# A change to a kernel

A Trainium2 kernel in raw Bass. Each change is traced through the code before it is run; then its result is given, and at the end why.

## The inputs

From the reference program:

~~~python
D_MODEL = 1024
BATCH = 1
SEQ = 1024
DEPTH = 1
EXPAND = 2
D_INNER = EXPAND * D_MODEL
D_CONV = D_INNER // 2
D_RET = D_INNER - D_CONV
RET_HEADS = 4
RET_QK_DIM = 256
RET_V_DIM = D_RET // RET_HEADS
CONV_WIDTH = 31
CHUNK = 128
ROPE_BASE = 10000.0
NORM_EPS = 1e-6
N_IN = 3 * D_CONV + 2 * RET_HEADS * RET_QK_DIM + 2 * D_RET
_first_inputs = first_inputs
_narrow_inputs = first_inputs
CHUNK_2 = 64
D_MIX = D_MODEL
HEAD_DIM = 64
GROUP_W = D_MIX // 4
A_GROUPS = GROUP_W // HEAD_DIM
A_BLOCK = 128
B_HEADS = GROUP_W // HEAD_DIM
B_PREV_CHUNKS = 8
B_BAND = (B_PREV_CHUNKS + 1) * CHUNK_2
REL_CLIP = 128
C_HEADS = GROUP_W // HEAD_DIM
IDX_HEADS = 8
IDX_DIM = 64
TOPK_MAX = 256
Q_BLOCK = 128
T5_BUCKETS = 32
T5_MAX_DIST = 128
N_MEM = 256
M_HEADS = GROUP_W // HEAD_DIM
DEEPNORM_ALPHA = (2 * DEPTH) ** 0.25
DEEPNORM_BETA = (8 * DEPTH) ** -0.25
LN_EPS = 1e-5
D_IN = sum(SPLITS)
_first_inputs_2 = second_inputs
_narrow_inputs_2 = second_inputs
CHUNK_3 = 64
D_FF = 2816
def setup_inputs(seed=0):
    out = dict(first_inputs(seed))
    for name, value in second_inputs(seed + 1).items():
        if name != "x":
            out[name + "_2"] = value
    for name, value in third_inputs(seed + 2).items():
        if name != "x":
            out[name + "_3"] = value
    return out
def setup_inputs(seed=0):
    import zlib
    import numpy as np
    out = dict(_drawn_inputs(seed))
    spreads = {}
    factors = {}
    for name, (base, spread) in spreads.items():
        noise = np.random.default_rng([zlib.crc32(name.encode()), seed]).standard_normal(out[name].shape)
        drawn = base * np.exp(spread * noise) if base else spread * noise
        out[name] = __import__('jax').numpy.asarray(drawn.astype(out[name].dtype))
    for name, factor in factors.items():
        out[name] = (out[name] * factor).astype(out[name].dtype)
    return out
~~~

## The kernel

This version passes the check below. Parts that the changes do not touch are left out, as marked.

~~~python
from contextlib import ExitStack
import numpy as np
import concourse.bass as bass
from concourse import mybir
F32 = mybir.dt.float32
F32R = mybir.dt.float32r
I32 = mybir.dt.int32
ACT = mybir.ActivationFunctionType
ALU = mybir.AluOpType
AXX = mybir.AxisListType.X
P = 128
S = 1024
D = 1024
KT = D // P
TT = S // P
HALF = 512
CONV_W = 31
PAD = CONV_W - 1
HEADS = 4
RET_DK = 256
NEG = -1.0e30
LOWEST = -3.0e38
TOPK = 256
BAND = 640
MEM = 256
D_FF = 2816
FT = D_FF // P
# ... lines 28 to 32 left out
COL = {}
# ... lines 34 to 42 left out
class Count:
    def __init__(self, eng, sem):
        self.eng, self.sem, self.n = eng, sem, 0
    def then(self, ins):
        self.n += 1
        ins.then_inc(self.sem, 1)
        self.eng.wait_ge(self.sem, self.n)
    def mark(self, ins):
        self.n += 1
        ins.then_inc(self.sem, 1)
    def settle(self):
        self.eng.wait_ge(self.sem, self.n)
def bcast(ap, offset, n, reps=P):
    return bass.AP(ap.tensor, offset, [[0, reps], [1, n]])
def build(nc, a, out):
    top = ExitStack()
    held = []
    def sem(name):
        held.append(nc.alloc_semaphore(name))
        return held[-1]
# ... lines 63 to 66 left out
    def at(kb, name, shape, dt=F32):
        size = 4 * int(np.prod(shape[1:]))
        assert kb * 1024 + size <= 206 * 1024, (name, kb, size)
        return nc.alloc_sbuf_tensor_at(name, shape, dt, offset=17 * 1024 + int(kb * 1024))
    with top:
        cols = at(0, "cols", [P, N_COLS])
        ident = at(2.5, "ident", [P, P])
# ... lines 74 to 79 left out
        pair = [top.enter_context(nc.psum_tensor(f"pair{i}", [P, 2, HALF], F32)) for i in range(4)]
# ... lines 81 to 83 left out
        def flat(pr):
            return pr[:, :, :].rearrange("p a b -> p (a b)")
# ... lines 86 to 117 left out
            def _(sp):
                sp.dma_start(cols[:], a["cols"]).then_inc(consts_in, 16)
                sp.dma_start(ident[:], a["ident"]).then_inc(consts_in, 16)
                sp.dma_start(adab[:], bcast(a["ada_b"], 0, 3 * D)).then_inc(consts_in, 16)
                for k in range(KT):
                    if k >= 3:
                        sp.wait_ge(ada_used, k - 2)
                    sp.dma_start(ada[:, k % 3, :], a["ada_w"][k * P:(k + 1) * P, :]).then_inc(ada_in[k % 3], 16)
                first_tiles(sp, a["w_conv"], 0, glu_w)
# ... lines 127 to 235 left out
        def products(bank, w, x, k, n_k, first=True, last=True):
# ... lines 237 to 491 left out
        rs = at(205.375, "rs", [P, 4, HEADS])
        qk_in = [sem(f"qk_in{s}") for s in range(2)]
        ret_in, gate_in, sc_mm, sc_ok = sem("ret_in"), sem("gate_in"), sem("sc_mm"), sem("sc_ok")
        kt_mm, kd_ok, o_mm, st_mm, st_ok = sem("kt_mm"), sem("kd_ok"), sem("o_mm"), sem("st_mm"), sem("st_ok")
        var_ok, rstd_ok, on_ok, ot_mm, ot_ok, gated = (sem("var_ok"), sem("rstd_ok"), sem("on_ok"), sem("ot_mm"),
                                                       sem("ot_ok"), sem("gated"))
# ... lines 498 to 520 left out
                def transposes(c):
                    pe.wait_ge(on_ok, HEADS * (c + 1))
                    if c:
                        pe.wait_ge(ot_ok, KT * c)
                    for j in range(KT):
                        last = nc.tensor.transpose(pair[0][:, j // 4, j % 4 * P:(j % 4 + 1) * P],
                                                   onorm[:, j // 2, j % 2 * P:(j % 2 + 1) * P], ident[:])
                    last.then_inc(ot_mm, 1)
# ... lines 529 to 628 left out
            def _(pool):
                for c in range(TT):
                    pool.wait_ge(ot_ok, KT * (c + 1))
                    pool.wait_ge(gate_in, 16 * (c + 1))
                    y = yrT[:, :, c * P:(c + 1) * P]
                    nc.gpsimd.tensor_tensor(y, y, gate_c[:], ALU.mult).then_inc(gated, 1)
# ... lines 635 to 648 left out
        with nc.Block() as block:
            @block.sync
            def _(sp):
                load_tiles(sp, a["conv_pw"], 2, KT - 2, pw_w, pw_split, 2)
            @block.gpsimd
            def _(pool):
                pool.sem_inc(pw_split, 2)
                split_tiles(pool, pw_parts, KT, pw_w, pw_hi, pw_split, pw_mm, 0)
# ... lines 657 to 680 left out
            def _(act):
# ... lines 682 to 688 left out
                for k in range(KT):
                    act.wait_ge(scaled_ok, k + 1)
                    nc.scalar.activation(cT[:, k, :], cT[:, k, :], ACT.Silu, bias=col("conv_ln_b", k),
                                         scale=col("conv_ln_g", k)).then_inc(act_ok, 1)
# ... lines 693 to 723 left out
        def project_out(tag, lhs, w_tile, w_order, w_loads, res_src, xt, tmp, small, g_bc, b_bc, g_src, b_src, dst,
                        hT=None, alpha=None, bias=None, first_norm=None,
                        prefetch=None, early=None):
# ... lines 727 to 730 left out
            norm_in, norm_sd, h_ok, tr_mm, tr_ok, h_out = (sem(tag + "_var"), sem(tag + "_sd"), sem(tag + "_h"),
                                                           sem(tag + "_tr"), sem(tag + "_trok"), sem(tag + "_hout"))
            own, rms_sq, lo_ok = sem(tag + "_dve"), sem(tag + "_sq"), sem(tag + "_lo")
# ... lines 734 to 759 left out
                    def transposes(t):
                        pe.wait_ge(h_ok, t + 1)
                        if t:
                            pe.wait_ge(lo_ok if parts else tr_ok, t)
                        for k in range(KT):
                            last = nc.tensor.transpose(pair[2][:, k // 4, k % 4 * P:(k % 4 + 1) * P],
                                                       xt[:, t % ring, k * P:(k + 1) * P], ident[:])
                        last.then_inc(tr_mm, 1)
# ... lines 768 to 856 left out
        h2 = nc.dram_tensor("h2", (S, D), F32, kind="Internal").ap()
# ... lines 858 to 864 left out
        project_out("out1", lambda k, t: (ycT if k < KT else yrT)[:, k % KT, t * P:(t + 1) * P],
                    lambda k: w_out_sb[:, k, :], range(2 * KT),
                    [(w_out_sb[:, k:k + 2, :], a["w_out"][:, k:k + 2, :], k) for k in range(0, 2 * KT, 2)], a["x"], xt1, tmp1, small1, lg_bc, lb_bc, a["ln_in_g"], a["ln_in_b"],
                    h2, hT=h2T, first_norm=(gate_bc, fg_bc, a["final_g"]),
                    prefetch=lambda sp: first_tiles(sp, a["w_ch2"], T2["iq"][0], ix_w))
# ... lines 870 to 872 left out
        vm = at(43, "vm", [P, 2, MEM])
# ... lines 874 to 877 left out
        chT = at(84, "chT", [P, 25, S])
# ... lines 879 to 884 left out
        SC_AT = {t: sum((u + 1) * P for u in range(2, t)) for t in range(2, TT)}
# ... lines 886 to 897 left out
        groups = [("a_u", 2, ACT.Gelu_apprx_tanh, 1.0), ("a_g", 2, ACT.Silu, 1.0), ("bq", 2, ACT.Identity, 0.125),
# ... lines 899 to 903 left out
        with nc.Block() as block:
            @block.sync
            def _(sp):
                load_tiles(sp, a["w_ch2"], chan("iq", 2), 2, ix_w, ix_mm, 2)
                sp.wait_ge(ix_mm, 5)
                sp.dma_start(wt[:, 0, :, :], a["w_ch2"][chan("ik"), :, :].rearrange("p (k c) -> p k c", k=KT))\
                    .then_inc(ix_w[0], 16)
                load_tiles(sp, a["w_ch2"], 0, 16, p2_w, p2_mm, 0)
                load_tiles(sp, a["w_ch2"], 20, 4, p2_w, p2_mm, 16)
            @block.gpsimd
            def _(pool):
                pool.dma_start(w_row[:], a["w_row2"][:, :, NR:N_R2]).then_inc(row_in, 16)
                pool.dma_start(b_row[:], a["b_row2"]).then_inc(row_in, 16)
                pool.dma_start(mem_sb[:], a["mem"].rearrange("(m p) d -> p m d", p=P)).then_inc(mem_in, 16)
                pool.dma_start(w_km[:], a["w_km"].rearrange("o p k -> p o k")).then_inc(mem_in, 16)
                pool.dma_start(w_vm[:], a["w_vm"]).then_inc(mem_in, 16)
                pool.wait_ge(row_mm, TT)
                pool.dma_start(w_row[:], a["w_row2"][:, :, 0:NR]).then_inc(row2_in, 16)
                pool.wait_ge(row2_in, 16)
            @block.tensor
            def _(pe):
# ... lines 925 to 939 left out
                pe.sem_inc(ix_mm, 2)
# ... lines 941 to 949 left out
                pe.sem_inc(p2_mm, 2)
# ... lines 951 to 986 left out
            def _(act):
                def row_evacuation(step, n):
                    for t in range(TT):
                        j = step * TT + t
                        act.wait_ge(row_mm, j + 1)
                        nc.scalar.activation(row2[:, t, n * NR:(n + 1) * NR], pair[2 + j % 4 // 2][:, j % 2, 0:NR],
                                             ACT.Copy).then_inc(row_ok, 1)
                act.sem_inc(ix_out, 2)
                act.wait_ge(bq_ok, 1)
                for i in range(5):
                    o = chan("iq", i) if i < 4 else chan("ik")
                    act.wait_ge(ix_mm, i + 3)
                    nc.scalar.activation(chT[:, o, :], flat(pair[i % 2]), ACT.Identity, bias=col("b_in_2", o),
                                         scale=0.125 if i < 4 else 1.0).then_inc(ix_out, 1)
                row_evacuation(0, 1)
                for n, (t, g) in enumerate(logits):
# ... lines 1003 to 1006 left out
                    nc.scalar.activation(relu[:, n % 2, 0:w], flat(pair[n % 4])[:, 0:w], ACT.Relu).then_inc(relu_ok, 1)
                row_evacuation(1, 0)
                for m in range(2):
                    act.wait_ge(memT_mm, m + 1)
                    nc.scalar.activation(memT[:, :, m * P:(m + 1) * P],
                                         flat(pair[m]).rearrange("p (k s) -> p k s", s=P), ACT.Copy).then_inc(memT_ok, 1)
                for i in range(4):
                    act.wait_ge(kv_mm, i + 1)
                    nc.scalar.activation((kmT if i < 2 else vm)[:, i % 2, :], pair[2 + i // 2][:, i % 2, 0:MEM],
                                         ACT.Copy).then_inc(kv_ok, 1)
                act.wait_ge(acc_ok, len(logits))
                act.sem_inc(p2_out, 2)
                n = 0
                for name, count, func, scale in groups:
                    for i in range(count):
                        o = chan(name, i)
                        act.wait_ge(p2_mm, n + 3)
                        nc.scalar.activation(chT[:, o, :], flat(pair[n % 2]), func, bias=col("b_in_2", o),
                                             scale=scale).then_inc(p2_out, 1)
                        n += 1
            @block.vector
            def _(dve):
# ... lines 1029 to 1035 left out
                for n, (t, g) in enumerate(logits):
                    w = (t + 1) * P
                    sc = choice[:, SC_AT[t]:SC_AT[t] + w]
# ... lines 1039 to 1042 left out
                    else:
                        dve.wait_ge(acc_ok, n)
                        nc.vector.scalar_tensor_tensor(sc, relu[:, n % 2, 0:w], iws[:, t, g:g + 1], sc, ALU.mult,
                                                       ALU.add).then_inc(acc_ok, 1)
# ... lines 1047 to 1052 left out
                for t in range(2, TT, 2):
                    pairs = [(topv[:, 8 * i:8 * i + 8], choice[:, SC_AT[t + i]:SC_AT[t + i] + (t + i + 1) * P])
                             for i in range(2)]
                    for n in range(TOPK // 8):
                        for best, sc in pairs:
                            if n:
                                dve.wait_ge(top_step, done - 1)
                            nc.vector.max(best, sc).then_inc(top_step, 1)
                            done += 1
                        for best, sc in pairs:
                            dve.wait_ge(top_step, done - 1)
                            nc.vector.match_replace(out=sc, in_to_replace=best, in_values=sc,
                                                    imm_value=LOWEST).then_inc(top_step, 1)
                            done += 1
                    for _, sc in pairs:
                        dve.wait_ge(top_step, done - 1)
                        nc.vector.tensor_scalar(sc, sc, LOWEST, NEG, ALU.is_gt, ALU.mult).then_inc(top_step, 1)
                        done += 1
        mixedT = at(52, "mixedT", [P, KT, S])
# ... lines 1072 to 1081 left out
        with nc.Block() as block:
            @block.sync
            def _(sp):
                sp.dma_start(wsT[:], a["a_wsT"]).then_inc(a_in, 16)
                sp.dma_start(a_g_bc[:], bcast(a["a_ln_g"], 0, MEM)).then_inc(a_in, 16)
                sp.dma_start(a_b_bc[:], bcast(a["a_ln_b"], 0, MEM)).then_inc(a_in, 16)
                sp.dma_start(a_row[:], a["a_bs"]).then_inc(a_in, 16)
            @block.scalar
            def _(act):
                nc.scalar.activation(row2[:, :, 0:MEM], row2[:, :, 0:MEM], ACT.Gelu_apprx_tanh).then_inc(a_gelu, 1)
                act.wait_ge(a_mv, 1)
                nc.scalar.activation(sda, mva[:, :, 1], ACT.Sqrt, bias=eps5[:]).then_inc(a_sd, 1)
            @block.vector
            def _(dve):
                chain = Count(dve, a_own)
# ... lines 1097 to 1099 left out
                for t in range(TT):
                    chain.mark(nc.vector.bn_stats(st6a[:, t, :], row2[:, t, 0:MEM]))
                chain.settle()
# ... lines 1103 to 1106 left out
                for t in range(TT):
                    chain.mark(nc.vector.scalar_tensor_tensor(row2[:, t, 0:MEM], row2[:, t, 0:MEM], mva[:, t, 0:1],
                                                              a_g_bc[:], ALU.subtract, ALU.mult))
                dve.wait_ge(a_sd, 1)
                chain.mark(nc.vector.reciprocal(rva, sda))
                chain.settle()
                for t in range(TT):
                    nc.vector.scalar_tensor_tensor(row2[:, t, 0:MEM], row2[:, t, 0:MEM], rva[:, t:t + 1], a_b_bc[:],
                                                   ALU.mult, ALU.add).then_inc(a_v_ok, 1)
                for c in range(2):
                    dve.wait_ge(a_mm, TT * (c + 1))
                    chain.then(nc.vector.tensor_tensor(mixedT[:, c, :], flat(pair[c]), chT[:, chan("a_u", c), :],
                                                       ALU.mult))
                    chain.then(nc.vector.tensor_tensor(mixedT[:, c, :], mixedT[:, c, :], chT[:, chan("a_g", c), :],
                                                       ALU.mult))
            @block.tensor
            def _(pe):
                pe.wait_ge(ws_ok, 1)
                for c in range(2):
                    for t in range(TT):
                        pe.wait_ge(a_v_ok, t + 1)
                        for i in range(2):
                            g = 2 * c + i
                            o = pair[c][64 * i:64 * i + 64, t // 4, t % 4 * P:(t % 4 + 1) * P]
                            nc.tensor.matmul(o, ones_row[:, 0:64], a_row[:, g * P:(g + 1) * P], start=True, stop=False)
# ... lines 1132 to 1303 stand in the diff
            return a["w_i3"][:, n, :]
# ... lines 1305 to 1312 stand in the diff
                    prefetch=lambda sp: load_rows(sp, w_i, 0, 2, p3_w, None), early=(wo2_early, 32))
        clear_semaphores(keep=p3_w)
        p3 = at(16, "p3", [P, 2 * KT, S])
        masks = at(80, "masks", [P, LEVELS + 1, P], I32)
        vi = at(116, "vi", [P, TT, HALF])
        p3_parts = (at(156.5, "p3_hi", [P, 2, KT, P], F32R), at(164.5, "p3_lo", [P, 2, KT, P], F32R))
        win = [at(148 + 4.125 * i, f"win{i}", [P, S + 16]) for i in range(2)]
        pool_inv = at(15, "pool_inv", [P, 4, 16])
        pool_w = at(13, "pool_w", [P, 4, P])
        lbs = at(4.25, "lbs", [P, 8, 4])
        p3_mm, p3_out, p3_hi, p3_split, i_mm, i_out = sem("p3_mm"), sem("p3_out"), sem("p3_hi_ok"), sem("p3_split"), sem("i_mm"), sem("i_out")
        c3_in, win_step, lb_dve, lb_act = sem("c3_in"), sem("win_step"), sem("lb_dve"), sem("lb_act")
        with nc.Block() as block:
            @block.sync
            def _(sp):
                load_rows(sp, w_i, 2, KT, p3_w, p3_split)
                load_tiles(sp, a["w_ch3"], 0, 2 * KT, p3_w, p3_split, KT)
            @block.gpsimd
            def _(pool):
                pool.dma_start(masks[:], a["levels"]).then_inc(c3_in, 16)
                pool.dma_start(pool_inv[:], a["pool_inv"]).then_inc(c3_in, 16)
                pool.dma_start(pool_w[:], a["pool_w"]).then_inc(c3_in, 16)
                pool.sem_inc(p3_split, 2)
                split_rows(pool, p3_parts, KT, p3_w, p3_hi, p3_split, p3_mm)
                split_tiles(pool, p3_parts, 2 * KT, p3_w, p3_hi, p3_split, p3_mm, KT)
                pool.wait_ge(c3_in, 48)
            @block.tensor
            def _(pe):
                pe.sem_inc(p3_mm, 2)
                multiply_rows(pe, p3_parts, h3T, KT, p3_split, p3_mm, i_mm, i_out)
                pe.wait_ge(i_out, 4)
                multiply_split(pe, p3_parts, h3T, 2 * KT, p3_split, p3_mm, p3_out, KT, 0)
            @block.scalar
            def _(act):
                act.sem_inc(p3_out, 2)
                for t in range(TT):
                    act.wait_ge(i_mm, t + 1)
                    nc.scalar.activation(vi[:, t, :], pair[t // 2][:, t % 2, :], ACT.Copy).then_inc(i_out, 1)
                act.wait_ge(lb_dve, 4)
                nc.scalar.activation(lbs[:, 1:3, :], lbs[:, 1:3, :], ACT.Exp).then_inc(lb_act, 1)
                for n, func in ((0, ACT.Copy), (1, ACT.Silu), (2, ACT.Sigmoid), (3, ACT.Silu)):
                    with act.Fori(0, 2) as i:
                        for s in range(2):
                            act.wait_ge(p3_mm, i * 2 + (KT + 4 * n + s + 3))
                            nc.scalar.activation(p3[:, bass.ds(i * 2 + (4 * n + s), 1), :], flat(pair[s]),
                                                 func).then_inc(p3_out, 1)
            @block.vector
            def _(dve):
                own = Count(dve, lb_dve)
                lb0, lb1 = col("hgrn_lb")[:, 0:4], col("hgrn_lb")[:, 4:8]
                own.then(nc.vector.tensor_tensor(lbs[:, 0, :], lb0, lb1, ALU.max))
                own.then(nc.vector.tensor_tensor(lbs[:, 1, :], lb0, lbs[:, 0, :], ALU.subtract))
                own.then(nc.vector.tensor_tensor(lbs[:, 2, :], lb1, lbs[:, 0, :], ALU.subtract))
                own.then(nc.vector.memset(win[0][:, 0:16], 0.0))
                own.then(nc.vector.memset(win[1][:, 0:16], 0.0))
                dve.wait_ge(lb_act, 1)
                own.then(nc.vector.tensor_tensor(lbs[:, 3, :], lbs[:, 1, :], lbs[:, 2, :], ALU.add))
                own.then(nc.vector.reciprocal(lbs[:, 4, :], lbs[:, 3, :]))
                own.then(nc.vector.tensor_tensor(lbs[:, 5, :], lbs[:, 1, :], lbs[:, 4, :], ALU.mult))
                own.then(nc.vector.tensor_scalar(lbs[:, 6, :], lbs[:, 5, :], -1.0, 1.0, ALU.mult, ALU.add))
                step = Count(dve, win_step)
                dve.wait_ge(c3_in, 48)
                for g, w in enumerate(POOL_WINDOWS):
# ... lines 1376 to 1379 left out
                    while m < w:
                        step.then(nc.vector.tensor_tensor(win[1 - i][:, 16:], win[i][:, 16:],
                                                          win[i][:, 16 - m:16 + S - m], ALU.add))
# ... lines 1383 to 1397 left out
        items = [(h, kind) for h in range(HEADS) for kind in kinds]
# ... lines 1399 to 1408 left out
        with nc.Block() as block:
# ... lines 1410 to 1425 left out
            def _(act):
                for h in range(HEADS):
                    f = p3[:, FT3 + h, :]
                    act.wait_ge(pre_dve, 3 + 2 * (h + 1))
                    nc.scalar.activation(f, f, ACT.Ln).then_inc(pre_act, 1)
                for g in range(4):
                    act.wait_ge(pool_mm, g + 1)
                    nc.scalar.activation(y3T[:, g, :], flat(pair[g]), ACT.Copy, scale=col("pool_scale", g)).then_inc(pool_ok, 1)
            @block.tensor
            def _(pe):
                for g in range(4):
                    for h in range(2):
                        last = nc.tensor.matmul(pair[g][:, h, :], pool_w[:, g, :], p3[:, g, h * HALF:(h + 1) * HALF],
                                                start=True, stop=True)
                    last.then_inc(pool_mm, 1)
        with nc.Block() as block:
            @block.vector
            def _(dve):
                def merge(n):
# ... lines 1445 to 1451 left out
                    m_ = masks[:, lev:lev + 1, :].broadcast_to([P, TT, P])
                    nc.vector.copy_predicated(score[:, h, :].rearrange("p (c s) -> p c s", s=P), m_,
                                              flat(pair[n % 4]).rearrange("p (c s) -> p c s", s=P)).then_inc(merged, 1)
# ... lines 1455 to 1482 left out
            def _(pool):
                for n, (h, kind) in enumerate(items):
                    if not has_diff(kind):
                        continue
                    pool.wait_ge(exp_ok, upto(n, has_exp))
                    if n >= 2 and upto(n - 2, has_mm):
                        pool.wait_ge(lv_mm, upto(n - 2, has_mm))
                    nc.gpsimd.tensor_tensor(ke[:, n % 2, :], kT3[:, h, :], dec_e[:, n % 2, :], ALU.mult).then_inc(ke_ok, 1)
            @block.scalar
            def _(act):
                def rows(n):
                    h, kind = items[n]
                    if kind == "end":
                        act.wait_ge(lv_mm, upto(n, has_mm))
                        nc.scalar.activation(kd_rows[:, h, :], flat(pair[n % 4]), ACT.Copy).then_inc(rows_ok, 1)
                for n in range(len(items) + 2):
                    if n < len(items):
                        h, kind = items[n]
                        e = dec_e[:, n % 2, :]
                        if has_diff(kind):
# ... lines 1503 to 1505 left out
                            nc.scalar.activation(e, e, ACT.Exp, scale=-1.0).then_inc(exp_ok, 1)
                        elif kind == "start":
# ... lines 1508 to 1510 left out
                            nc.scalar.activation(e, p3[:, FT3 + h, :], ACT.Exp).then_inc(exp_ok, 1)
# ... lines 1512 to 1514 left out
            def _(pe):
                for n, (h, kind) in enumerate(items):
# ... lines 1517 to 1519 left out
                    if n >= 4:
# ... lines 1521 to 1523 left out
                        elif was == "end":
                            pe.wait_ge(rows_ok, items[n - 4][0] + 1)
# ... lines 1526 to 1529 left out
                    for c in range(TT):
                        tok = slice(c * P, (c + 1) * P)
# ... lines 1532 to 1549 left out
        with nc.Block() as block:
            @block.sync
            def _(sp):
                for k in (4, 6):
                    sp.dma_start(w_o3[:, k:k + 2, :], a["w_out3"][:, k:k + 2, :]).then_inc(wo3_early, 16)
            @block.tensor
            def _(pe):
                def transposes(c):
                    pe.wait_ge(on3_ok, c + 1)
                    if c:
                        pe.wait_ge(y3_ok, c)
                    for h in range(HEADS):
                        last = nc.tensor.transpose(pair[2][:, 0, h * P:(h + 1) * P], on3[:, h, :], ident[:])
                    last.then_inc(ot3_mm, 1)
                for c in range(TT):
                    tok = slice(c * P, (c + 1) * P)
# ... lines 1566 to 1585 left out
            def _(act):
                b = p3[:, FT3:FT3 + HEADS, :].rearrange("p h (c s) -> p h c s", s=P)
                nc.scalar.activation(elast[:], b[:, :, :, P - 1], ACT.Exp).then_inc(el_ok, 1)
                for c in range(TT):
# ... lines 1590 to 1593 left out
                    for h in range(HEADS):
                        nc.scalar.activation(sq3[:, h, :], pair[0][:, c % 2, h * P:(h + 1) * P], ACT.Square,
                                             accum_out=ms3[:, h:h + 1]).then_inc(sq3_ok, 1)
# ... lines 1597 to 1599 left out
            def _(dve):
# ... lines 1601 to 1603 left out
                def gate(c):
                    dve.wait_ge(ot3_mm, c + 1)
                    tok = slice(c * P, (c + 1) * P)
# ... lines 1607 to 1632 left out
        project_out("out3", lambda k, t: y3T[:, k, t * P:(t + 1) * P], lambda k: w_o3[:, k, :],
# ... lines 1634 to 1637 left out
                    prefetch=lambda sp: first_tiles(sp, a["w_up"], 0, up_w), early=(wo3_early, 32))
# ... lines 1639 to 1644 left out
        with nc.Block() as block:
            @block.sync
            def _(sp):
                load_tiles(sp, a["w_up"], 2, 2 * FT - 2, up_w, up_split, 2)
                sp.wait_ge(up_split, 2 + 2 * FT)
                for n in range(2):
                    sp.dma_start(wt[:, n, :, :], a["w_down"][:, n, :].rearrange("p (k c) -> p k c", k=KT))\
                        .then_inc(dn_w[n], 16)
            @block.gpsimd
            def _(pool):
                pool.sem_inc(up_split, 2)
                split_tiles(pool, up_parts, 2 * FT, up_w, up_hi, up_split, up_mm, 0)
            @block.tensor
            def _(pe):
                pe.sem_inc(up_mm, 2)
                multiply_split(pe, up_parts, h4T, 2 * FT, up_split, up_mm, up_free, 0, 0, pairs=(0, 1, 2, 3))
            @block.scalar
            def _(act):
                w0, b0 = COL["conv_w_3"][0], COL["conv_b_3"][0]
                act.sem_inc(gelu_ok, 1)
                with act.Fori(0, FT // 2) as i:
                    for j in range(4):
                        act.wait_ge(up_mm, i * 4 + (j + 3))
                        act.wait_ge(g_ok, i * 2 + (j // 2 + 1))
                        nc.scalar.activation(ua[:, j, :], flat(pair[j]), ACT.Identity,
                                             bias=cols[:, bass.ds(i * 4 + (b0 + j), 1)],
                                             scale=cols[:, bass.ds(i * 4 + (w0 + 4 * FT + j), 1)]).then_inc(lin_ok, 1)
# ... lines 1672 to 1695 left out
        NG = TT // 2
# ... lines 1697 to 1709 left out
        with nc.Block() as block:
# ... lines 1711 to 1766 left out
            def _(pe):
                pe.sem_inc(dn_used, 2)
                def steps(g, i, first, last_):
                    for s in range(2):
                        pe.wait_ge(dn_lo_ok, i * 4 + (g * 2 * FT + 2 * s + 2))
                        for t in range(NG):
                            if g and first and s == 0:
                                pe.wait_ge(dn_res, t + 1)
                            for h in range(2):
                                tok = slice(t * P, (t + 1) * P)
# ... lines 1777 to 1846 left out
    mask = np.where(i[None, None, :] >= i[:, None, None], gamma[None, :, None] ** -(i[:, None, None] + 1.0), 0.0)
# ... lines 1848 to 1917 left out
~~~

## The check

Each version is built for the chip and then run in the instruction-level simulator with its race detector on. The run must end, and the outputs must be finite and agree with the reference within bounds. A version can fail by a data race, a semaphore race, a deadlock, NaN or inf, wrong values, a read of memory that it has not written, or a refusal by the build. The simulator fills memory that was never written with NaN and refuses most reads of bytes that still belong to an earlier tile.

## Change 1, to the kernel above

~~~diff
--- before.py
+++ after.py
@@ -1132,172 +1132,203 @@
                             last = nc.tensor.matmul(o, row2[:, t, g * 64:(g + 1) * 64], wsT[:, g, :], start=False,
                                                     stop=True)
                         last.then_inc(a_mm, 1)
-        def attention(tag, groups, s_ring, pt_ring, o_sb, small, loads, prefetch=None):
-            items = [(g, t, h) for g in groups for t in range(TT) for h in range(HEADS)]
-            n_items = len(items)
-            sc_mm, sc_max, own, ex_ok, tr_mm, pt_ok, pv_mm = (sem(tag + x) for x in (
-                "_sc", "_max", "_dve", "_exp", "_tr", "_pt", "_pv"))
-            o_ok, ot_mm, quad_ok, bias_in = (sem(tag + x) for x in ("_o", "_ot", "_quad", "_bias"))
-            nmax, sums, rsum, mx = small[:, 0:4], small[:, 4:12], small[:, 12:16], small[:, 16:20]
-            def at_end(n, lag):
-                m = n - lag
-                return (m - 3) // 4 if m >= 3 and m % 4 == 3 and m < n_items else None
-            with nc.Block() as block:
-                @block.sync
-                def _(sp):
-                    for to, src in loads[0]:
-                        sp.dma_start(to, src).then_inc(bias_in, 16)
-                    if prefetch:
-                        prefetch(sp)
-                @block.tensor
-                def _(pe):
-                    for n in range(n_items + 9):
-                        if n < n_items:
-                            g, t, h = items[n]
-                            first, tiles = g["span"](t)
-                            r = 64 * (h % 2)
-                            if n >= 2:
-                                pe.wait_ge(ex_ok, n - 1)
-                            for c0 in range(0, tiles * P, HALF):
-                                w = min(HALF, tiles * P - c0)
-                                last = nc.tensor.matmul(pair[n % 2][:, c0 // HALF, 0:w],
-                                                        chT[r:r + 64, g["q"] + h // 2, t * P:(t + 1) * P],
-                                                        g["keys"](h)[:, first * P + c0:first * P + c0 + w],
-                                                        start=True, stop=True)
-                            last.then_inc(sc_mm, 1)
-                        m = n - 2
-                        if 0 <= m < n_items:
-                            g, t, h = items[m]
-                            pe.wait_ge(ex_ok, m + 1)
-                            if m:
-                                pe.wait_ge(pt_ok, m)
-                            for k in range(g["span"](t)[1]):
-                                last = nc.tensor.transpose(pair[2][:, k // 4, k % 4 * P:(k % 4 + 1) * P],
-                                                           s_ring[:, m % 3, k * P:(k + 1) * P], ident[:])
-                            last.then_inc(tr_mm, 1)
-                        m = n - 3
-                        if 0 <= m < n_items:
-                            g, t, h = items[m]
-                            u = m // 4
-                            first, tiles = g["span"](t)
-                            pe.wait_ge(pt_ok, m + 1)
-                            if h == 0 and u >= 2:
-                                pe.wait_ge(quad_ok, u - 1)
-                            for k in range(tiles):
-                                last = nc.tensor.matmul(pair[3][:, u % 2, h * 64:(h + 1) * 64],
-                                                        pt_ring[:, m % 2, k * P:(k + 1) * P], g["v"](first + k, h),
-                                                        start=(k == 0), stop=(k == tiles - 1))
-                            last.then_inc(pv_mm, 1)
-                        u = at_end(n, 5)
-                        if u is not None:
-                            pe.wait_ge(o_ok, u + 1)
-                            for i in range(2):
-                                last = nc.tensor.transpose(pair[3][:, u % 2, (2 + i) * P:(3 + i) * P],
-                                                           o_sb[:, i * P:(i + 1) * P], ident[:])
-                            last.then_inc(ot_mm, 1)
-                @block.scalar
-                def _(act):
-                    for n in range(n_items + 2):
-                        if n < n_items:
-                            g, t, h = items[n]
-                            w = g["span"](t)[1] * P
-                            act.wait_ge(sc_max, n + 1)
-                            if n >= 3 and g["bias"] is None:
-                                act.wait_ge(tr_mm, n - 2)
-                            src = s_ring[:, n % 3, 0:w] if g["bias"] else flat(pair[n % 2])[:, 0:w]
-                            nc.scalar.activation(s_ring[:, n % 3, 0:w], src, ACT.Exp, bias=nmax[:, n % 4:n % 4 + 1],
-                                                 accum_out=sums[:, n % 8:n % 8 + 1]).then_inc(ex_ok, 1)
-                        m = n - 2
-                        if 0 <= m < n_items:
-                            w = items[m][0]["span"](items[m][1])[1] * P
-                            act.wait_ge(tr_mm, m + 1)
-                            if m >= 2:
-                                act.wait_ge(pv_mm, m - 1)
-                            nc.scalar.activation(pt_ring[:, m % 2, 0:w], flat(pair[2])[:, 0:w], ACT.Copy).then_inc(pt_ok, 1)
-                @block.vector
-                def _(dve):
-                    chain = Count(dve, own)
-                    dve.wait_ge(bias_in, 16 * len(loads[0]))
-                    for corner in loads[1]:
-                        chain.mark(nc.vector.memset(corner, NEG))
-                    chain.settle()
-                    for n in range(n_items + 9):
-                        if n < n_items:
-                            g, t, h = items[n]
-                            w = g["span"](t)[1] * P
-                            s_, p_, m_ = s_ring[:, n % 3, 0:w], flat(pair[n % 2])[:, 0:w], mx[:, n % 4:n % 4 + 1]
-                            dve.wait_ge(sc_mm, n + 1)
-                            if n >= 4:
-                                dve.wait_ge(ex_ok, n - 3)
-                            if g["bias"] is None:
-                                chain.then(nc.vector.reduce_max(m_, p_, AXX))
-                            else:
-                                if n >= 3:
-                                    dve.wait_ge(tr_mm, n - 2)
-                                bias, mask = g["bias"](h, t, w), g["mask"](t)
-                                a0, a1 = p_, bias
-                                if mask is not None:
-                                    chain.then(nc.vector.tensor_tensor(s_, p_, bias, ALU.add))
-                                    a0, a1 = s_, mask
-                                chain.then(nc.vector.tensor_tensor_reduce(out=s_, in0=a0, in1=a1, scale=1.0,
-                                                                          scalar=LOWEST, op0=ALU.add, op1=ALU.max,
-                                                                          accum_out=m_))
-                            nc.vector.tensor_scalar(nmax[:, n % 4:n % 4 + 1], m_, -1.0, None, ALU.mult).then_inc(sc_max, 1)
-                        u = at_end(n, 4)
-                        if u is not None:
-                            dve.wait_ge(pv_mm, 4 * (u + 1))
-                            chain.then(nc.vector.reciprocal(rsum, sums[:, u % 2 * 4:u % 2 * 4 + 4]))
-                            if u:
-                                dve.wait_ge(ot_mm, u)
-                            for h in range(HEADS):
-                                last = nc.vector.tensor_scalar(o_sb[:, h * 64:(h + 1) * 64],
-                                                               pair[3][:, u % 2, h * 64:(h + 1) * 64],
-                                                               rsum[:, h:h + 1], None, ALU.mult)
-                            last.then_inc(o_ok, 1)
-                        u = at_end(n, 6)
-                        if u is not None:
-                            g, t, _ = items[4 * u]
-                            dve.wait_ge(ot_mm, u + 1)
-                            tok = slice(t * P, (t + 1) * P)
-                            nc.vector.tensor_tensor(mixedT[:, g["out"]:g["out"] + 2, tok],
-                                                    pair[3][:, u % 2, 2 * P:4 * P].rearrange("p (c s) -> p c s", s=P),
-                                                    chT[:, g["gate"]:g["gate"] + 2, tok], ALU.mult).then_inc(quad_ok, 1)
-        s_x = at(84, "s_x", [P, 3, BAND])
-        pt_x = at(91.5, "pt_x", [P, 2, BAND])
-        o_x = at(96.5, "o_x", [P, 2 * P])
-        small_x = at(97.5, "small_x", [P, 32])
         bias_b = [at(200.75, "bias_b0", [P, 2, BAND]), at(45, "bias_b1", [P, 2, BAND])]
+        t5 = at(148, "t5", [P, HEADS, S])
+        w_o2 = at(116, "w_o2", [P, KT, D])
+        small_x = at(94, "small_x", [P, 32])
+        nmax, sums, mx = small_x[:, 0:4], small_x[:, 4:12], small_x[:, 12:16]
+        sums_rep = at(95, "sums_rep", [P, 2, 2, 64])
+        gated_rep = at(96, "gated_rep", [P, 2, P])
         def chan_keys(name):
             return lambda h: chT[64 * (h % 2):64 * (h % 2) + 64, chan(name, h // 2), :]
         def row_values(name):
             at0 = R2[name][0]
             return lambda kt, h: row2[:, kt, at0 + h * 64:at0 + (h + 1) * 64]
+        s_x, pt_x = at(84, "s_x", [P, 4, BAND]), at(5, "pt_x", [P, 4, BAND])
+        s_c, pt_c = at(100, "s_c", [P, 4, S]), at(164, "pt_c", [P, 4, S])
         group_m = {"q": chan("mq"), "gate": chan("mg"), "out": 6, "span": lambda t: (0, 2), "bias": None, "mask": None,
                    "keys": lambda h: kmT[64 * (h % 2):64 * (h % 2) + 64, h // 2, :],
-                   "v": lambda kt, h: vm[:, kt, h * 64:(h + 1) * 64]}
+                   "v": lambda kt, h: vm[:, kt, h * 64:(h + 1) * 64], "s": s_x, "pt": pt_x}
         group_b = {"q": chan("bq"), "gate": chan("bg"), "out": 2, "span": lambda t: (max(0, t - 4), min(t + 1, 5)),
                    "bias": lambda h, t, w: bias_b[h // 2][:, h % 2, BAND - w:BAND], "mask": lambda t: None,
-                   "keys": chan_keys("bk"), "v": row_values("bv")}
-        loads_b = [(b[:], a["bias_b"][:, 2 * i:2 * i + 2, :]) for i, b in enumerate(bias_b)]
-        corners_b = [b[0:64, :, BAND - 64:BAND] for b in bias_b] + [b[64:128, :, 0:64] for b in bias_b]
-        attention("mb", [group_m, group_b], s_x, pt_x, o_x, small_x, (loads_b, corners_b))
-        t5 = at(84, "t5", [P, HEADS, S])
-        s_c = at(100, "s_c", [P, 3, S])
-        pt_c = at(112, "pt_c", [P, 2, S])
-        o_c = at(164, "o_c", [P, 2 * P])
-        small_c = at(165, "small_c", [P, 32])
+                   "keys": chan_keys("bk"), "v": row_values("bv"), "s": s_x, "pt": pt_x}
         group_c = {"q": chan("cq"), "gate": chan("cg"), "out": 4, "span": lambda t: (0, t + 1),
                    "bias": lambda h, t, w: t5[:, h, S - w:S],
                    "mask": lambda t: choice[:, SC_AT[t]:SC_AT[t] + (t + 1) * P] if t >= 2 else None,
-                   "keys": chan_keys("ck"), "v": row_values("cv")}
-        w_o2 = at(120, "w_o2", [P, KT, D])
+                   "keys": chan_keys("ck"), "v": row_values("cv"), "s": s_c, "pt": pt_c}
+        items = [(g, t, p) for g in (group_m, group_b, group_c) for t in range(TT) for p in range(2)]
+        N_ITEMS, FIRST_C = len(items), 4 * TT
+        def width(n):
+            return items[n][0]["span"](items[n][1])[1] * P
+        units = []
+        last_unit = []
+        for n in range(N_ITEMS):
+            tiles = width(n) // P
+            for hh in range(2):
+                units += [(n, hh, k0, min(4, tiles - k0)) for k0 in range(0, tiles, 4)]
+            last_unit.append(len(units))
+        units_of = [[u for u in range(len(units)) if units[u][0] == n] for n in range(N_ITEMS)]
+        t_bank = [pair[2][:, 0, :], pair[2][:, 1, :]]
+        biased = [0]
+        for n in range(N_ITEMS):
+            biased.append(biased[-1] + (2 if items[n][0]["bias"] else 0))
+        at_bias, at_c, sc_mm, drained, maxed, sc_max, ex_ok = (sem("at_" + x) for x in (
+            "bias", "t5", "sc", "drained", "maxed", "max", "exp"))
+        tr_mm, pt_ok, pv_mm, rs_ok, rep_ok, mixed_ok, corner_ok = (sem("at_" + x) for x in (
+            "tr", "pt", "pv", "rs", "rep", "mixed", "corner"))
         wo2_early = sem("wo2_early")
-        def first_of_w_o2(sp):
-            for k in (0, KT - 1):
-                sp.dma_start(w_o2[:, k, :], a["w_out2"][:, k, :]).then_inc(wo2_early, 16)
-        attention("cc", [group_c], s_c, pt_c, o_c, small_c,
-                  ([(t5[:], a["bias_c"])],
-                   [t5[0:64, :, S - 64:S]]), prefetch=first_of_w_o2)
+        def o_slot(m):
+            return pair[3][:, m % 2, 0:P]
+        def rep_slot(m):
+            return pair[3][:, m % 2, P:2 * P]
+        with nc.Block() as block:
+            @block.sync
+            def _(sp):
+                for i, b in enumerate(bias_b):
+                    sp.dma_start(b[:], a["bias_b"][:, 2 * i:2 * i + 2, :]).then_inc(at_bias, 16)
+                sp.dma_start(t5[:], a["bias_c"]).then_inc(at_c, 16)
+                sp.wait_ge(mixed_ok, FIRST_C)
+                for k in range(2):
+                    sp.dma_start(w_o2[:, k, :], a["w_out2"][:, k, :]).then_inc(wo2_early, 16)
+            @block.tensor
+            def _(pe):
+                def scores(n):
+                    g, t, p = items[n]
+                    first, _ = g["span"](t)
+                    if n:
+                        if items[n - 1][0]["bias"]:
+                            pe.wait_ge(drained, biased[n])
+                        else:
+                            pe.wait_ge(ex_ok, 2 * n)
+                    for c0 in range(0, width(n), HALF):
+                        w = min(HALF, width(n) - c0)
+                        for hh in range(2):
+                            r = 64 * hh
+                            last = nc.tensor.matmul(pair[hh][:, c0 // HALF, 0:w],
+                                                    chT[r:r + 64, g["q"] + p, t * P:(t + 1) * P],
+                                                    g["keys"](2 * p + hh)[:, first * P + c0:first * P + c0 + w],
+                                                    start=True, stop=True)
+                            if c0 + w == width(n):
+                                last.then_inc(sc_mm, 1)
+                def transposes(n):
+                    for u in units_of[n]:
+                        _, hh, k0, count = units[u]
+                        pe.wait_ge(ex_ok, 2 * n + hh + 1)
+                        if u >= 2:
+                            pe.wait_ge(pt_ok, u - 1)
+                        for k in range(count):
+                            last = nc.tensor.transpose(t_bank[u % 2][:, k * P:(k + 1) * P],
+                                                       items[n][0]["s"][:, n % 2 * 2 + hh, (k0 + k) * P:(k0 + k + 1) * P],
+                                                       ident[:])
+                        last.then_inc(tr_mm, 1)
+                def values(n):
+                    g, t, p = items[n]
+                    first, tiles = g["span"](t)
+                    pe.wait_ge(pt_ok, last_unit[n])
+                    if n >= 2:
+                        pe.wait_ge(mixed_ok, n - 1)
+                    for k in range(tiles):
+                        for hh in range(2):
+                            last = nc.tensor.matmul(o_slot(n)[64 * hh:64 * hh + 64, :], g["v"](first + k, 2 * p + hh),
+                                                    g["pt"][:, n % 2 * 2 + hh, k * P:(k + 1) * P],
+                                                    start=(k == 0), stop=(k == tiles - 1))
+                    pe.wait_ge(rs_ok, n + 1)
+                    nc.tensor.transpose(rep_slot(n), sums_rep[:, n % 2, :, :].rearrange("p h d -> p (h d)"),
+                                        ident[:]).then_inc(pv_mm, 1)
+                pe.wait_ge(corner_ok, 1)
+                for n in range(N_ITEMS + 2):
+                    if n < N_ITEMS:
+                        scores(n)
+                    if 0 <= n - 1 < N_ITEMS:
+                        transposes(n - 1)
+                    if n >= 2:
+                        values(n - 2)
+            @block.scalar
+            def _(act):
+                def exponent(n, hh):
+                    g, t, p = items[n]
+                    s_ = g["s"][:, n % 2 * 2 + hh, 0:width(n)]
+                    act.wait_ge(sc_max, 2 * n + hh + 1)
+                    if g["bias"] is None and n >= 2:
+                        act.wait_ge(tr_mm, last_unit[n - 2])
+                    nc.scalar.activation(s_, s_ if g["bias"] else flat(pair[hh])[:, 0:width(n)], ACT.Exp,
+                                         bias=nmax[:, n % 2 * 2 + hh:n % 2 * 2 + hh + 1],
+                                         accum_out=sums[:, n % 4 * 2 + hh:n % 4 * 2 + hh + 1]).then_inc(ex_ok, 1)
+                def copies(n, hh):
+                    for u in units_of[n]:
+                        _, h_, k0, count = units[u]
+                        if h_ != hh:
+                            continue
+                        act.wait_ge(tr_mm, u + 1)
+                        if n >= 2:
+                            act.wait_ge(pv_mm, n - 1)
+                        nc.scalar.activation(items[n][0]["pt"][:, n % 2 * 2 + hh, k0 * P:(k0 + count) * P],
+                                             t_bank[u % 2][:, 0:count * P], ACT.Copy).then_inc(pt_ok, 1)
+                for n in range(N_ITEMS + 1):
+                    for hh in range(2):
+                        if n >= 1:
+                            copies(n - 1, hh)
+                        if n < N_ITEMS:
+                            exponent(n, hh)
+            @block.vector
+            def _(dve):
+                def maxima(n, hh):
+                    g, t, p = items[n]
+                    w, i = width(n), n % 2 * 2 + hh
+                    s_, p_, m_ = g["s"][:, i, 0:w], flat(pair[hh])[:, 0:w], mx[:, i:i + 1]
+                    dve.wait_ge(sc_mm, 2 * n + hh + 1)
+                    if n >= 2:
+                        dve.wait_ge(ex_ok, 2 * (n - 2) + hh + 1)
+                    if g["bias"] is None:
+                        nc.vector.reduce_max(m_, p_, AXX).then_inc(maxed, 1)
+                    else:
+                        if n >= 2:
+                            dve.wait_ge(tr_mm, last_unit[n - 2])
+                        bias, mask = g["bias"](2 * p + hh, t, w), g["mask"](t)
+                        if mask is None:
+                            nc.vector.tensor_tensor_reduce(out=s_, in0=p_, in1=bias, scale=1.0, scalar=LOWEST,
+                                                           op0=ALU.add, op1=ALU.max, accum_out=m_).then_inc(maxed, 1)
+                            dve.wait_ge(maxed, 2 * n + hh + 1)
+                            dve.sem_inc(drained, 1)
+                        else:
+                            nc.vector.tensor_tensor(s_, p_, bias, ALU.add).then_inc(drained, 1)
+                            dve.wait_ge(drained, biased[n] + hh + 1)
+                            nc.vector.tensor_tensor_reduce(out=s_, in0=s_, in1=mask, scale=1.0, scalar=LOWEST,
+                                                           op0=ALU.add, op1=ALU.max, accum_out=m_).then_inc(maxed, 1)
+                    dve.wait_ge(maxed, 2 * n + hh + 1)
+                    nc.vector.tensor_scalar(nmax[:, i:i + 1], m_, -1.0, None, ALU.mult).then_inc(sc_max, 1)
+                def reciprocals(n):
+                    dve.wait_ge(ex_ok, 2 * n + 2)
+                    if n >= 2:
+                        dve.wait_ge(pv_mm, n - 1)
+                    at0 = n % 4 * 2
+                    nc.vector.reciprocal(sums_rep[:, n % 2, :, :], sums[:, at0:at0 + 2].rearrange(
+                        "p (h o) -> p h o", o=1).broadcast_to([P, 2, 64])).then_inc(rs_ok, 1)
+                def mix(n):
+                    g, t, p = items[n]
+                    tok = slice(t * P, (t + 1) * P)
+                    dve.wait_ge(pv_mm, n + 1)
+                    nc.vector.tensor_tensor(gated_rep[:, n % 2, :], rep_slot(n), chT[:, g["gate"] + p, tok],
+                                            ALU.mult).then_inc(rep_ok, 1)
+                    dve.wait_ge(rep_ok, n + 1)
+                    nc.vector.tensor_tensor(mixedT[:, g["out"] + p, tok], o_slot(n), gated_rep[:, n % 2, :],
+                                            ALU.mult).then_inc(mixed_ok, 1)
+                dve.wait_ge(at_bias, 32)
+                for b in bias_b:
+                    nc.vector.memset(b[0:64, :, BAND - 64:BAND], NEG)
+                    nc.vector.memset(b[64:128, :, 0:64], NEG)
+                dve.wait_ge(at_c, 16)
+                nc.vector.memset(t5[0:64, :, S - 64:S], NEG).then_inc(corner_ok, 1)
+                dve.wait_ge(corner_ok, 1)
+                for n in range(N_ITEMS + 3):
+                    if n < N_ITEMS:
+                        maxima(n, 0)
+                    if 0 <= n - 1 < N_ITEMS:
+                        reciprocals(n - 1)
+                    if n < N_ITEMS:
+                        maxima(n, 1)
+                    if n >= 3:
+                        mix(n - 3)
         h3T = (at(84, "h3_hi", [P, KT, S], F32R), at(174, "h3_lo", [P, KT, S], F32R))
         p3_w = [sem(f"p3_w{s}") for s in range(2)]
         def w_i(n):
@@ -1305,8 +1336,8 @@
         h3 = nc.dram_tensor("h3", (S, D), F32, kind="Internal").ap()
         ALPHA = float(2.0 ** 0.25)
         project_out("out2", lambda k, t: mixedT[:, k, t * P:(t + 1) * P], lambda k: w_o2[:, k, :],
-                    [0, KT - 1] + list(range(1, KT - 1)),
-                    [(w_o2[:, k:k + 2, :], a["w_out2"][:, k:k + 2, :], k + 1) for k in range(1, KT - 1, 2)], h2,
+                    range(KT),
+                    [(w_o2[:, k:k + 2, :], a["w_out2"][:, k:k + 2, :], k) for k in range(2, KT, 2)], h2,
                     at(152, "xt2", [P, 2, D]), None, at(160, "small4", [P, 32]), at(161, "lg2", [P, D]),
                     at(165, "lb2", [P, D]), a["ln_g2"], a["ln_b2"], h3, hT=h3T, alpha=ALPHA,
                     bias=(at(169, "bo2", [P, D]), a["b_out2"]),
~~~

### Trace

1. Hunk one removes `attention`, which ran twice (M+B, then C), and the overlays of each run. It adds one block over 48 items of two heads each.
 - Scores go in `pair[0]`/`pair[1]` by `hh`, transposes in the two banks of `pair[2]`, and values with a reciprocal transpose in the two banks of `pair[3]`.
 - New SBUF places: `s_x` 84, `pt_x` 5, `small_x` 94, `sums_rep` 95, `gated_rep` 96, `s_c` 100, `w_o2` 116, `t5` 148, `pt_c` 164.
 - New semaphores are `at_*`; `wo2_early` stays.
 Hunk two changes the weight order of `out2` and its loads.

2. Places in KiB. `s_x` is 4·640·4 = 10, so 84..94; `small_x` at 94, `sums_rep` 95..96, `gated_rep` 96..97. All lie in `chT` (from 84, 4 per channel) channels 0..3, which are `a_u`/`a_g`, read only in the block before. `s_c` is 100..116 (channels 4..7), `w_o2` 116..148 (8..15), `t5` 148..164 (16..19), `pt_c` 164..180 (20..23). The loads `0, 16` and `20, 4`, with `iq` loaded apart, put the four `iq` channels at 16..19. `iq` is finished, so loading `t5` at once harms nothing.

3. Is `pt_c` written over `mq`/`mg` too early? M is items 0..15, C starts at 32. The copies of item 32 need its `tr_mm`; PE issues that after `values(30)`, which waited for `mixed_ok` 29. M is long finished.

4. Does `s_c` destroy B operands? `maxima(32,0)` waits `sc_mm` 65, later than `scores(31)`, and the Trainium skill says matmuls complete in program order, so `bq`/`bk` reads are done. If `bg` sat in channels 4..7, `mix(31)` at DVE trip 34 would read after the overwrite. The channel table is left out, but the removed code put `s_c`, `pt_c` and the first `w_o2` tile over channels 4..9, and the first two entries after `a_g` begin with `bq`. Nothing printed places `bg` below 8. The prefetch into channels 8, 9 is held by `sp.wait_ge(mixed_ok, FIRST_C)`, that is 32, set when `mix(31)` completes.

5. `pt_x` covers 5..15. Persistent names printed nearby are `cols` (0), `ident` (2.5..3), later `lbs` (4.25), `pool_w` (13) and `pool_inv` (15); the last three are written later. Lines 74 to 79 are left out. No printed tile in 5..15 is live here; the `out2` prefetch comes after this block.

6. Scores. `pe.wait_ge(drained, biased[n])` or `pe.wait_ge(ex_ok, 2 * n)`. n=0: none. n=1: `ex_ok` 2, both exps have read the PSUM. n=16: previous is M, `ex_ok` 32. n=17: `biased[17]` = 2. n=47: `biased[47]` = 62. Unmasked items increment `drained` by `dve.sem_inc` after `dve.wait_ge(maxed, ...)`, so the sequencer cannot fire it early; masked items attach it to the `tensor_tensor` that reads PSUM. Each increment is waited out on DVE before the next, and all come from DVE. The two row tiles (rows 0 and 64) write different banks, so no row-tile conflict.

7. Could DVE read `pair[0]` while PE still writes it? The increment comes only at `c0 + w == width(n)`, on the last chunk for that `hh`; the later `hh=1` chunk goes to `pair[1]`. Closed.

8. Transposes. At u≥2, `pt_ok` ≥ u-1 means copy u-2 of the same bank is done. An 8-tile C item has four units: third waits for copy of the first, both `hh=0`, issued by ACT in `copies(n,0)` before anything of `hh=1`. A single-unit item waits only for the previous item. ACT walks units in the same order as PE, so `last_unit` counts match.

9. Values. Two 64-partition groups interleave with `start` at k=0 in one bank. By the Trainium skill a start clears bits only in the quadrants written; `hh=0` writes quadrants 0-1, `hh=1` 2-3. Then a transpose goes to columns 128..255 of that bank: it clears bits, not data, and both groups have ended. Bank n%2 is reused after `mixed_ok` n-1, so `mix(n-2)` has read it.

10. Are the new DVE operands legal? `mix` has one PSUM and one SBUF input in each instruction. `reciprocal` reads a broadcast [P,2,64], all SBUF. The transposed result has partition 64·hh+d holding 1/sum per query, the same layout as `o_slot` and the gate channel, so the product equals the old normalised, transposed and gated output.

11. Small rings. `nmax`/`mx` slot n%2·2+hh: `maxima(n,hh)` waits `ex_ok` 2(n-2)+hh+1. `sums` n%4: by `maxima(n,0)`, DVE has passed `reciprocals(n-2)`, which waited `pv_mm` n-3, covering `rs_ok` of n-4. `sums_rep` waits `pv_mm` n-1. `gated_rep` n%2: `pv_mm` n+1 implies `mixed_ok` n-1. `s` slots wait `tr_mm` `last_unit[n-2]` on whichever engine writes first; `pt` waits `pv_mm` n-1.

12. Deadlock? At trip n: PE `scores(n)` needs ACT or DVE trip n-1. `transposes(n-1)` needs exps of trip n-1 and copies of ACT trip n, which depend on it only unit by unit. `values(n-2)` needs `copies(n-2)` (ACT n-1), `reciprocals(n-2)` and `mix(n-4)` (DVE n-1). DVE `reciprocals(n-1)` needs `pv_mm` n-2, that is `values(n-3)` in PE trip n-1. `mix(n-3)` at DVE n needs `values(n-3)`. ACT `exponent(n,0)` needs `maxima(n,0)`, which stands ahead of `reciprocals(n-1)`. No cycle. Ends: PE 50 trips, ACT 49, DVE 51, reaching item 47 each.

13. The corner memsets: four have no increment and only the last carries `corner_ok`. DVE is strict FIFO by the Trainium skill, and the removed code relied on the same form (last of four writes to `o_sb` signalled PE). DVE waits on `corner_ok` 1 before use, after the full 32 and 16 of the DMAs.

14. Hunk two: early tiles 0 and 1 give 2·16 = 32, matching `early`. `range(KT)` places k=2,4,6 at positions 2,4,6, so the third entry is k. `w_o2` ends at 148, below `xt2` at 152; `h3_hi` ends at 116. Weights 2..7 overwrite C channels only in the next block.

15. The riskiest new access is the `w_o2` and `s_c` overlay of B channels while one block runs B and C together; the `mixed_ok` wait at 32 and `sc_mm` order close it. What remains is unseen residents of 5..15. Forecast: the version should pass.

Verdict before the run: it passes the check (chance of passing: 85 in 100).

### Result

The version passed the check. It also gave the right result on a Trainium2 chip.

## Why change 1 passed

A near version failed with a data race:

~~~text
PsumBankConflict: PSUM bank conflict (core 0): DVE READ(pair3) and the earlier PE WRITE(pair3) both use PSUM bank 7, partitions 0-31, and nothing orders them: the earlier instruction is PE instruction #4630 and engine DVE is only synchronized with PE instructions through #4621.
Prior Instruction I-9168 :  PE Matmult wait:S[at_rs]>=2 out=[dt.float32@pair3_set+896:[[1024, 128], [1, 128]]] in=[dt.float32@ident_50_set:[[128, 128], [1, 128]], dt.float32@sums_rep_9105_set+128:[[256, 128], [1, 128]]] start_tensor_calc=True stop_tensor_calc=True is_transpose=True tile_size=(128, 128) tile_position=(0, 0)  update:S[at_pv]++1
[cut]
~~~

From that version to this one:

~~~diff
--- before.py
+++ after.py
@@ -1169,5 +1169,5 @@
             last_unit.append(len(units))
         units_of = [[u for u in range(len(units)) if units[u][0] == n] for n in range(N_ITEMS)]
-        t_bank = [pair[2][:, 0, :], pair[2][:, 1, :], pair[3][:, 0, :]]
+        t_bank = [pair[2][:, 0, :], pair[2][:, 1, :]]
         biased = [0]
         for n in range(N_ITEMS):
@@ -1179,7 +1179,7 @@
         wo2_early = sem("wo2_early")
         def o_slot(m):
-            return pair[3][:, 1, m % 2 * 256:m % 2 * 256 + P]
+            return pair[3][:, m % 2, 0:P]
         def rep_slot(m):
-            return pair[3][:, 1, m % 2 * 256 + P:m % 2 * 256 + 256]
+            return pair[3][:, m % 2, P:2 * P]
         with nc.Block() as block:
             @block.sync
@@ -1215,8 +1215,8 @@
                         _, hh, k0, count = units[u]
                         pe.wait_ge(ex_ok, 2 * n + hh + 1)
-                        if u >= 3:
-                            pe.wait_ge(pt_ok, u - 2)
+                        if u >= 2:
+                            pe.wait_ge(pt_ok, u - 1)
                         for k in range(count):
-                            last = nc.tensor.transpose(t_bank[u % 3][:, k * P:(k + 1) * P],
+                            last = nc.tensor.transpose(t_bank[u % 2][:, k * P:(k + 1) * P],
                                                        items[n][0]["s"][:, n % 2 * 2 + hh, (k0 + k) * P:(k0 + k + 1) * P],
                                                        ident[:])
@@ -1264,5 +1264,5 @@
                             act.wait_ge(pv_mm, n - 1)
                         nc.scalar.activation(items[n][0]["pt"][:, n % 2 * 2 + hh, k0 * P:(k0 + count) * P],
-                                             t_bank[u % 3][:, 0:count * P], ACT.Copy).then_inc(pt_ok, 1)
+                                             t_bank[u % 2][:, 0:count * P], ACT.Copy).then_inc(pt_ok, 1)
                 for n in range(N_ITEMS + 1):
                     for hh in range(2):
~~~

The tightest place is `pair[3]`, where PE writes values and the reciprocal transpose while DVE multiplies the item before. `o_slot` and `rep_slot` choose the bank by `m % 2`. From item 2 on, `values(n)` does `pe.wait_ge(mixed_ok, n - 1)` before its first write, so `mix(n-2)`, the last reader of that bank, is done. `mix(n)` waits `pv_mm` n+1. Neighbouring items therefore use different banks.

The near version kept that wait but put both parities into `pair[3][:, 1, ...]`, 256 columns apart, since a third transpose bank took `pair[3][:, 0, :]`. Its message fits: `pair3_set+896` is 512+256+128, which is `rep_slot(1)`, and `S[at_rs]>=2` is the wait for item 1. `values(1)` has no `mixed_ok` wait. The DVE reader is not named; it is likely `mix(0)`. PE #4621 fits the last matmul of `scores(3)`, which DVE awaits just before `mix(0)`; then come four transposes, four value matmuls and the item's transpose, #4630.

Different columns did not help. The Trainium skill's PSUM page says engines collide by bank and 32-partition quadrant, not by address, and the message names bank 7, partitions 0-31. With the bank chosen by parity, the existing wait is enough.

The trace in hindsight. The forecast was right. Step 9 decided it: "Bank n%2 is reused after `mixed_ok` n-1, so `mix(n-2)` has read it."

Two details are false. Step 8: "third waits for copy of the first, both `hh=0`". The four units of an 8-tile item run hh 0, 0, 1, 1, so the third is `hh=1`; it still waits for a copy of `hh=0`. Step 6: "Each increment is waited out on DVE before the next". `dve.sem_inc(drained, 1)` has no wait on `drained` after it; the wait on `maxed` stands before it.

Steps 2 to 4 rest on the left-out channel table, and step 5 on left-out residents of 5..15. The pass supports those placements for this run. Step 15 ranked the SBUF overlay as riskiest; the near run shows the bank split mattered as well.

To carry over. When a pipeline lets PE fill the next item's PSUM result while DVE reads the last, check that a wait with a lag of two items goes with two banks, not two column ranges of one bank.
